# A change to a kernel

A Trainium2 kernel in Tile. Each change is traced through the code before it is run; then its result is given, and at the end why.

## The inputs

From the reference program:

~~~python
D_MODEL = 2048
BATCH = 1
SEQ = 256
DEPTH = 1
DEC_BATCH = 8
DEC_SEQ = 1
PAST_LEN = 2048
PAGE_SIZE = 128
D_MIX = D_MODEL
D_A = D_MIX // 2
D_B = D_MIX - D_A
H_A = 4
DK = D_A // H_A
DV = D_A // H_A
G_B = 8
CONV_W = 3
D_FF = 5504
CHUNK = 64
GATE_CAP = 15.0
EPS = 1e-6
D_IN_TOT = 4 * D_A + 2 * H_A + 3 * D_B
kernel_name = "hymba_mlstm_shortconv_macaron_step"
_drawn_inputs = setup_inputs
def setup_inputs(seed: int = 0) -> dict:
    key = jax.random.key(seed)
    ks = iter(jax.random.split(key, 32))
    f32 = jnp.float32
    def nrm(shape, scale):
        return jax.random.normal(next(ks), shape, f32) * scale
    def gain(shape):
        return 1.0 + nrm(shape, 0.05)
    b_in = jax.random.normal(next(ks), (DEPTH, H_A), f32) * 0.1
    b_fg = 3.0 + jax.random.normal(next(ks), (DEPTH, H_A), f32) * 0.1
    return {
        "x_prompt": nrm((BATCH, SEQ, D_MODEL), 1.0),
        "x_sample": nrm((DEC_BATCH, DEC_SEQ, D_MODEL), 1.0),
        "state_mlstm_C": nrm((DEPTH, DEC_BATCH, H_A, DK, DV), 0.1),
        "state_mlstm_n": nrm((DEPTH, DEC_BATCH, H_A, DK), 0.1),
        "state_mlstm_m": nrm((DEPTH, DEC_BATCH, H_A), 1.0),
        "state_conv": nrm((DEPTH, DEC_BATCH, CONV_W - 1, D_B), 1.0),
        "norm_ffn1": gain((DEPTH, D_MODEL)),
        "ffn1_gate": nrm((DEPTH, D_MODEL, D_FF), D_MODEL ** -0.5),
        "ffn1_up": nrm((DEPTH, D_MODEL, D_FF), D_MODEL ** -0.5),
        "ffn1_down": nrm((DEPTH, D_FF, D_MODEL), D_FF ** -0.5),
        "norm_mix": gain((DEPTH, D_MODEL)),
        "w_in": nrm((DEPTH, D_MODEL, D_IN_TOT), D_MODEL ** -0.5),
        "b_gates": jnp.concatenate([b_in, b_fg], axis=-1),
        "conv_w": nrm((DEPTH, CONV_W, D_B), CONV_W ** -0.5),
        "conv_b": nrm((DEPTH, D_B), 0.02),
        "norm_mlstm": gain((DEPTH, D_A)),
        "norm_conv": gain((DEPTH, D_B)),
        "w_out": nrm((DEPTH, D_MIX, D_MODEL), D_MIX ** -0.5),
        "norm_ffn2": gain((DEPTH, D_MODEL)),
        "ffn2_gate": nrm((DEPTH, D_MODEL, D_FF), D_MODEL ** -0.5),
        "ffn2_up": nrm((DEPTH, D_MODEL, D_FF), D_MODEL ** -0.5),
        "ffn2_down": nrm((DEPTH, D_FF, D_MODEL), D_FF ** -0.5),
        "norm_final": gain((D_MODEL,)),
    }
def setup_inputs(seed=0):
    import zlib
    import numpy as np
    out = dict(_drawn_inputs(seed))
    spreads = {}
    factors = {'conv_b': 4.82, 'norm_mlstm': 3.775, 'norm_ffn2': 3.65}
    for name, (base, spread) in spreads.items():
        noise = np.random.default_rng([zlib.crc32(name.encode()), seed]).standard_normal(out[name].shape)
        drawn = base * np.exp(spread * noise) if base else spread * noise
        out[name] = __import__('jax').numpy.asarray(drawn.astype(out[name].dtype))
    for name, factor in factors.items():
        out[name] = (out[name] * factor).astype(out[name].dtype)
    return out
~~~

## The kernel

This version passes the check below. Parts that the changes do not touch are left out, as marked.

~~~python
from contextlib import ExitStack
import concourse.bass as bass
import concourse.tile as tile
from concourse import mybir
from concourse.masks import make_identity
from concourse._compat import with_exitstack
F32 = mybir.dt.float32
F32R = mybir.dt.float32r
F16 = mybir.dt.float16
AF = mybir.ActivationFunctionType
ALU = mybir.AluOpType
D = 2048
KB = D // 128
SEQ = 256
NS = 8
T = SEQ + NS
DFF = 5504
NFB = DFF // 128
HALVES = (range(0, 22), range(22, NFB))
DA = 1024
NH = 4
HD = 256
EPS = 1e-6
CAP = 15.0
WK = 8
WARM = 8
SW, SX, S3 = 2.0**14, 2.0**8, 2.0**8
SA = {"1": 2.0**9, "2": 2.0**7}
SEEN = 16
SUMS = (2.0**20, 2.0**60)
SQUARES = (2.0, 2.0**29)
NSTAT = 320
FIRST = [(0, 1), (1, 1)] + [(k, 2) for k in range(2, KB, 2)]
V_N1, V_MIX, V_N2, V_FIN = 0, 16, 32, 48
V_ML, V_NC, V_CB, V_CW = 64, 72, 80, 88
NV = 112
Q, K, V, O, GB, GC, XC = (8 * i for i in range(7))
def head_blocks(hd):
    return [p + 2 * hd + i for p in (Q, K, V) for i in range(2)]
def conv_blocks(cb):
    return [GC + cb, XC + cb, GB + cb]
MIX_ORDER = "h0 c0 c1 h1 c2 c3 h2 c4 c5 h3 c6 c7 o0 o1 o2 o3 o4 o5 o6 o7".split()
def mix_blocks(item):
    n = int(item[1])
    return {"h": head_blocks, "c": conv_blocks, "o": lambda ob: [O + ob]}[item[0]](n)
def weight_plan(a):
    plan = []
    def add(key, src, n, m=128):
        parts = -(-n // WK)
        cut = [n * i // parts for i in range(parts + 1)]
        for k0, k1 in zip(cut, cut[1:]):
            plan.append((key, src[:, k0:k1, :], k1 - k0, m, False))
    def ffn(layer, first):
        gu, d = a[f"w{layer}gu"], a[f"w{layer}d"]
        for half, blocks in enumerate(HALVES):
            for j in blocks:
                if j >= first:
                    add((layer, "g", j), gu[j, 0], KB)
                    add((layer, "u", j), gu[j, 1], KB)
            for db in range(KB):
                b0, b1 = blocks[0], blocks[-1] + 1
                add((layer, "d", half, db), d[db][:, b0:b1, :], b1 - b0)
    four = a["w1gu"][0:2].rearrange("j g p k m -> p (j g) k m")
    for k0, n in FIRST:
        plan.append(("four", four[:, :, k0 : k0 + n, :], 4 * n, 128, True))
    ffn("1", 2)
    add("gates", a["wg"], KB, 64)
    for item in MIX_ORDER:
        for b in mix_blocks(item):
            add(("in", b), a["win"][b], KB)
    for db in range(KB):
        add(("out", db), a["wout"][db], KB)
    ffn("2", 0)
    return plan
def hymba_step(tc: tile.TileContext, a: dict):
    with tc.tile_pool(name="verdict", bufs=1) as pool:
        bad = pool.tile([1, 1], mybir.dt.int32, name="bad")
        step(tc, a, bad)
        again = tc.nc.values_load(bad, min_val=0, max_val=1)
    with tc.If(again > 0):
        step(tc, a)
@with_exitstack
def step(ctx: ExitStack, tc: tile.TileContext, a: dict, bad=None):
    nc = tc.nc
    PSUM = bass.MemoryType.PSUM
    half_size = bad is not None
    PART = F16 if half_size else F32R
    sw, sx, s3 = (SW, SX, S3) if half_size else (1.0, 1.0, 1.0)
    sa = SA if half_size else {"1": 1.0, "2": 1.0}
    AHEAD = 5 if half_size else 3
    const = ctx.enter_context(tc.tile_pool(name="const", bufs=1))
    hpool = ctx.enter_context(tc.tile_pool(name="hpool", bufs=1))
    xpool = ctx.enter_context(tc.tile_pool(name="xpool", bufs=1))
    wpool = ctx.enter_context(tc.tile_pool(name="wpool", bufs=3))
    tmp = ctx.enter_context(tc.tile_pool(name="tmp", bufs=2))
    psum = ctx.enter_context(tc.tile_pool(name="psum", bufs=4, space=PSUM))
    vecs = const.tile([128, NV], F32, name="vecs")
    h = []
    hpair = []
    for kb in range(0, KB, 2):
        t = hpool.tile([128, 2, T], F32, name=f"h{kb}", tag=f"h{kb}")
        hpair.append(t)
        h += [t[:, 0, :], t[:, 1, :]]
    bg = const.tile([64, 1], F32, name="bg")
    nc.gpsimd.dma_start(bg, a["bg"])
    ctx.enter_context(tc.manual_schedule())
    nc.scalar.dma_start(h[0], a["xt"][:, 0, :])
    nc.scalar.dma_start(vecs, a["vecs"])
    ones = const.tile([128, 128], F32, name="ones")
    nc.vector.memset(ones, 1.0)
    warm = const.tile([128, 1], F32, name="warm")
    nc.vector.memset(warm, 0.0)
    nc.scalar.copy(warm, warm)
    for _ in range(WARM):
        idle = psum.tile([128, 512], F32, tag="ps", name="idle", bufs=8)
        nc.tensor.matmul(idle[:, :128], ones, ones, start=True, stop=True)
    zeros = const.tile([128, SEQ], F32, name="zeros")
    nc.vector.memset(zeros, 0.0)
    rs, eps = {}, {}
    for n, g in ((D, 1.0 / (sw * sx)), (D, 1.0), (HD, 1.0), (128, 1.0)):
        rs[n, g] = s = (g / (2.0 * n)) ** (1.0 / 3.0)
        eps[n, g] = const.tile([128, 1], F32, name=f"eps{n}_{g}")
        nc.vector.memset(eps[n, g], EPS / (s * s))
    gains = vecs
    if half_size:
        gains = const.tile([128, V_FIN], F32, name="gains")
        nc.vector.tensor_scalar_mul(gains, vecs[:, :V_FIN], sx)
    ident = const.tile([128, 128], F32, name="ident")
    make_identity(nc, ident)
    plan = weight_plan(a)
    ready = []
    def high(dst, src, scale=1.0):
        if half_size or not isinstance(scale, float):
            nc.scalar.activation(dst, src, AF.Copy, scale=scale)
        else:
            nc.scalar.copy(dst, src)
    def low(dst, src, hi, scale=1.0):
        hi = hi if half_size else hi.bitcast(F32)
        if half_size or not isinstance(scale, float):
            nc.vector.scalar_tensor_tensor(
                dst, src, scale, hi, op0=ALU.mult, op1=ALU.subtract
            )
        else:
            nc.vector.tensor_tensor(dst, src, hi, op=ALU.subtract)
    def fetch():
        if not plan:
            return
        key, src, n, m, four = plan.pop(0)
        raw = wpool.tile([128, WK, 128], F32, tag="wraw", name="wraw", bufs=AHEAD + 1)[:, :n, :m]
        dst = raw.rearrange("p (f k) m -> p f k m", f=4) if four else raw
        nc.sync.dma_start(dst, src)
        hi = wpool.tile([128, WK, 128], PART, tag="whi", name="whi", bufs=AHEAD + 1)
        high(hi[:, :n, :m], raw, sw)
        lo = wpool.tile([128, WK, 128], PART, tag="wlo", name="wlo", bufs=AHEAD + 1)
        low(lo[:, :n, :m], raw, hi[:, :n, :m], sw)
        ready.append((key, hi, lo, n))
    seq, agenda = [0], {}
    def at(delta, fn, *args):
        agenda.setdefault(int(seq[0]) + delta, []).append((fn, args))
    def tick(step=None):
        if step is None:
            seq[0] = int(seq[0]) + 1
        else:
            seq[0] += step
        for fn, args in agenda.pop(seq[0], []):
            fn(*args)
    def bank():
        return psum.tile([128, 512], F32, tag="ps", name="ps", bufs=8)
    def three(ps, wh, wl, xk, first, last):
        nc.tensor.matmul(ps, wh, xk[:, 0, :], start=first, stop=False)
        nc.tensor.matmul(ps, wh, xk[:, 1, :], start=False, stop=False)
        nc.tensor.matmul(ps, wl, xk[:, 0, :], start=False, stop=last)
    def product(key, x, order, m=128):
# ... lines 174 to 176 left out
        while k < len(order):
            while plan and len(ready) < AHEAD:
                fetch()
            got, hi, lo, n = ready.pop(0)
# ... lines 181 to 210 left out
    def t264(tag, bufs=2, p=128):
        return tmp.tile([p, T], F32, tag=tag, name=tag, bufs=bufs)
    def split(dst, src, scale):
        high(dst[:, 0, :], src, scale)
        low(dst[:, 1, :], src, dst[:, 0, :], scale)
    stat = squares = None
    stats, norms, verdicts = [], [], []
    if half_size:
        stat = const.tile([128, NSTAT], F32, name="stat")
        nc.gpsimd.memset(stat, 2.0 * SUMS[0])
        squares = const.tile([128, 8], F32, name="squares")
    def watch(ps, rows=None):
        if half_size:
            j = len(stats)
            stats.append(j)
            for r in rows or [slice(0, 128)]:
                nc.vector.tensor_reduce(
                    stat[r, j : j + 1], ps[r, T - SEEN : T], axis=mybir.AxisListType.X,
                    op=ALU.add, apply_absolute_value=True,
                )
    def watch_norm(ssum):
        if half_size:
            j = 2 * len(norms)
            norms.append(j)
            for i, op in enumerate((ALU.min, ALU.add)):
                nc.vector.tensor_reduce(
                    squares[:, j + i : j + i + 1], ssum, axis=mybir.AxisListType.X, op=op
                )
    def judge(x, bounds):
        n = x.shape[-1]
        ok = tmp.tile([128, NSTAT], F32, tag="ok", name="ok", bufs=1)[:, :n]
        nc.vector.tensor_scalar(ok, x, bounds[0], None, op0=ALU.is_ge)
        nc.vector.scalar_tensor_tensor(
            ok, x, bounds[1], ok, op0=ALU.is_le, op1=ALU.mult
        )
        all_ok = const.tile([128, 1], F32, name=f"verdict{len(verdicts)}")
        nc.vector.tensor_reduce(all_ok, ok, axis=mybir.AxisListType.X, op=ALU.min)
        verdicts.append(all_ok)
    def rsqrt(out, ssum, n, g=1.0, later=False):
        s = rs[n, g]
        y = t264("rs_y", 1)
        w = ssum.shape[-1]
        nc.scalar.activation(
            y[:, :w], ssum, AF.Abs_reciprocal_sqrt, bias=eps[n, g], scale=1.0 / (n * s * s)
        )
        def newton():
            q = t264("rs_q", 1)
            nc.vector.scalar_tensor_tensor(
                q[:, :w], y[:, :w], -1.0, y[:, :w], op0=ALU.mult, op1=ALU.mult
            )
            nc.vector.scalar_tensor_tensor(
                q[:, :w], ssum, n * EPS, q[:, :w], op0=ALU.add, op1=ALU.mult
            )
            nc.vector.scalar_tensor_tensor(
                out, q[:, :w], 3.0 * n * s * s, y[:, :w], op0=ALU.add, op1=ALU.mult
            )
        if later:
            return newton
        newton()
    def column_sums(*src):
        ps = bank()[:, : src[0].shape[-1]]
        for i, s in enumerate(src):
            nc.tensor.matmul(ps, ones, s, start=(i == 0), stop=(i == len(src) - 1))
        return ps
    class Norm:
        def __init__(self, tag, col):
            self.tag, self.col, self.x, self.acc = tag, col, [None] * KB, None
        def block(self, kb, by_act=False):
            self.cut(kb)
            self.square(kb, by_act)
        def cut(self, kb):
            x = xpool.tile([128, 2, T], PART, tag=f"x{kb}", name=f"x{self.tag}{kb}")
            split(x, h[kb], gains[:, self.col + kb : self.col + kb + 1])
            self.x[kb] = x
            return x
        def square(self, kb, by_act=False):
            new = self.acc is None
            sq = t264("acc", 1) if new else t264("sq")
            if by_act:
                nc.scalar.activation(sq, h[kb], AF.Square)
            else:
                nc.gpsimd.tensor_tensor(sq, h[kb], h[kb], op=ALU.mult)
            if new:
                self.acc = sq
            else:
                nc.gpsimd.tensor_tensor(self.acc, self.acc, sq, op=ALU.add)
        def finish(self, *rest, last=False):
            self.r = t264("rstd", 1)
            self.ssum = column_sums(self.acc, *rest)
            rsqrt(self.r, self.ssum, D, 1.0 if last else 1.0 / (sw * sx))
            if not last:
                at(2, watch_norm, self.ssum)
    def ffn(layer, norm, done, start=None):
        with tc.tile_pool(name=f"act_{norm.tag}", bufs=1) as apool:
            first = True
            for half, blocks in enumerate(HALVES):
                act = {}
                for i, j in enumerate(blocks):
# ... lines 309 to 328 left out
                    t = apool.tile([128, 2, T], PART, tag=f"a{i}", name=f"a{i}")
# ... lines 330 to 332 left out
                for db in range(KB):
                    ps = product((layer, "d", half, db), act, list(blocks))
                    nc.vector.scalar_tensor_tensor(
                        h[db], ps, 0.5 / (sw * sa[layer]), h[db], op0=ALU.mult, op1=ALU.add
                    )
                    if half == 1:
# ... lines 339 to 341 left out
    def ahead(part):
        k0, n = part
        if k0:
            nc.sync.dma_start(
                hpair[k0 // 2][:, k0 % 2 : k0 % 2 + n, :], a["xt"][:, k0 : k0 + n, :]
            )
        for kb in range(k0, k0 + n):
            n1.block(kb, kb % 2 == 0)
    nm = Norm("m", V_MIX)
    ffn("1", n1, nm.block, lambda: products4(n1.x, ahead))
    n2 = Norm("2", V_N2)
    mix(tc, a, nm, n2, h, dict(
        const=const, tmp=tmp, psum=psum, ident=ident, ones=ones, zeros=zeros, vecs=vecs, bg=bg,
        product=product, split=split, rsqrt=rsqrt, column_sums=column_sums, t264=t264,
        bank=bank, at=at, tick=tick, watch=watch, high=high, low=low, PART=PART, s3=s3,
        out_scale=1.0 / (sw * s3),
    ))
    nf = Norm("f", V_FIN)
    def done(kb):
        gain = vecs[:, V_FIN + kb : V_FIN + kb + 1]
        if kb < KB - 1:
            nf.square(kb)
            nc.scalar.activation(h[kb], h[kb], AF.Copy, scale=gain)
        else:
            sq = t264("sq")
            nc.vector.tensor_tensor(sq, h[kb], h[kb], op=ALU.mult)
            nf.finish(sq, last=True)
            nc.scalar.activation(h[kb], h[kb], AF.Copy, scale=gain)
    early = []
    def judge_early():
        early.append(len(stats))
        judge(stat[:, : early[0]], SUMS)
    if half_size:
        at(2 * NFB + 2 * KB - 8, judge_early)
    ffn("2", n2, done)
# ... lines 377 to 382 left out
    if half_size:
        watch_norm(nf.ssum)
        judge(stat[:, early[0] : len(stats)], SUMS)
        judge(squares, SQUARES)
        ps = bank()[:1, :1]
        for i, v in enumerate(verdicts):
            nc.tensor.matmul(
                ps, v, ones[:, :1], start=(i == 0), stop=(i == len(verdicts) - 1)
            )
        some = const.tile([1, 1], F32, name="some")
        nc.vector.tensor_scalar(some, ps, 128.0 * len(verdicts) - 0.5, None, op0=ALU.is_lt)
        nc.vector.tensor_copy(bad, some)
def mix(tc, a, nm, n2, h, e):
# ... lines 396 to 398 left out
    ident, bg = e["ident"], e["bg"]
    product, split, rsqrt, column_sums, t264 = (
        e["product"], e["split"], e["rsqrt"], e["column_sums"], e["t264"])
    bank, at, tick = e["bank"], e["at"], e["tick"]
    watch, high, low, PART = e["watch"], e["high"], e["low"], e["PART"]
    all_k = range(KB)
    def project(b, out=None, tag="ta"):
        ps = product(("in", b), nm.x, all_k)
        z = out if out is not None else t264(tag)
        nc.vector.tensor_tensor(z, ps, nm.r, op=ALU.mult)
        watch(ps)
        return z
    outer = ExitStack()
    keep = outer.enter_context(tc.tile_pool(name="keep", bufs=1))
    x3 = [None] * 16
    for cb in range(8):
        x3[8 + cb] = keep.tile([128, 2, T], PART, tag=f"yb{cb}", name=f"yb{cb}")
    ha = [keep.tile([128, 2, T], F32, tag=f"ha{i}", name=f"ha{i}") for i in range(NH)]
    inner = ExitStack()
    mp = inner.enter_context(tc.tile_pool(name="mixp", bufs=1))
    psg = product("gates", nm.x, all_k, m=64)
    nm.finish()
    zg = t264("ta", p=64)
    nc.vector.tensor_tensor(zg, psg, nm.r[:64], op=ALU.mult)
    watch(psg, [slice(0, 4), slice(32, 36)])
    bg15 = const.tile([64, 1], F32, name="bg15")
    nc.vector.tensor_scalar_mul(bg15, bg, 1.0 / CAP)
    gl = mp.tile([64, T], F32, name="gl")
    la, lb, lc = (t264(tag, p=64) for tag in ("tb", "tc", "yc"))
    f = slice(32, 64)
    rows = mp.tile([8, 2 * HD + 2], F32, tag="r", name="rows")
    rows = rows[:4, : 2 * SEQ].rearrange("p (j t) -> p j t", j=2)
    drows = tc.dram_tile([4, 2, SEQ], F32, name="drows")
    icol = mp.tile([128, 2, 4], F32, name="icol")
    sm = mp.tile([8, 6, 4], F32, name="sm")
    mi, ms, si, wi, em, rd = (sm[:, i, :] for i in range(6))
    m0 = mp.tile([8, 4], F32, name="m0")
    nc.gpsimd.dma_start(m0, a["m0"])
    buf = mp.tile([128, 8, NS, 2], F32, name="buf")
    nc.gpsimd.dma_start(buf, a["conv0"])
    cvp = mp.tile([128, 8, 2], F32, name="cvp")
    cvs = mp.tile([128, 8, NS, 2], F32, name="cvs")
    def gates_cap():
        nc.scalar.activation(zg, zg, AF.Tanh, bias=bg15, scale=1.0 / CAP)
        nc.vector.tensor_scalar_mul(gl, zg, CAP)
        nc.scalar.activation(la[f], gl[f], AF.Abs)
        nc.scalar.activation(la[f], la[f], AF.Exp, scale=-1.0)
    def gates_log():
        nc.vector.tensor_scalar_add(lb[f], la[f], 2.0)
        nc.vector.reciprocal(lb[f], lb[f])
        nc.vector.tensor_tensor(la[f], la[f], lb[f], op=ALU.mult)
        nc.vector.tensor_tensor(lb[f], la[f], la[f], op=ALU.mult)
        nc.vector.tensor_scalar_mul(lc[f], lb[f], 1.0 / 15.0)
    def gates_series():
        for n in (13, 11, 9, 7, 5, 3):
            nc.vector.scalar_tensor_tensor(
                lc[f], lc[f], 1.0 / n, lb[f], op0=ALU.add, op1=ALU.mult
            )
    def gates_rows():
        nc.vector.scalar_tensor_tensor(lc[f], lc[f], 1.0, la[f], op0=ALU.add, op1=ALU.mult)
        nc.vector.tensor_scalar_min(lb[f], gl[f], 0.0)
        nc.vector.scalar_tensor_tensor(gl[f], lc[f], -2.0, lb[f], op0=ALU.mult, op1=ALU.add)
        nc.vector.tensor_copy(rows[:, 0, :], gl[32:36, :SEQ])
        nc.vector.tensor_tensor_scan(
            rows[:, 1, :], rows[:, 0, :], gl[0:4, :SEQ], 0.0, op0=ALU.add, op1=ALU.max
        )
        nc.gpsimd.dma_start(drows, rows)
        nc.gpsimd.dma_start(a["m_p"], rows[:, 1, SEQ - 1 : SEQ])
    def gates_by_token():
        pst = bank()
        for sb in range(2):
# ... lines 470 to 476 left out
        gs = mp.tile([8, 64], F32, name="gs")
        nc.vector.tensor_copy(gs, pst[:8, 128:192])
        nc.vector.tensor_tensor(mi, gs[:, 32:36], m0, op=ALU.add)
        nc.vector.tensor_tensor(ms, mi, gs[:, 0:4], op=ALU.max)
        nc.vector.tensor_tensor(si, mi, ms, op=ALU.subtract)
        nc.vector.tensor_tensor(wi, gs[:, 0:4], ms, op=ALU.subtract)
        nc.scalar.activation(sm[:, 2:4, :], sm[:, 2:4, :], AF.Exp)
        nc.scalar.activation(em, ms, AF.Exp, scale=-1.0)
        nc.gpsimd.dma_start(a["m_s"], ms)
    for n, fn in enumerate((gates_cap, gates_log, gates_series, gates_rows, gates_by_token)):
        at(n + 1, fn)
    class Head:
        def __init__(self, hd):
            self.hd = hd
            self.n = mp.tile([8, HD], F32, tag="n", name="n")
            nc.gpsimd.dma_start(self.n, a["n0"][:, hd])
            at(4, self.load_decays)
            at(5, self.mask_log_f)
# ... lines 495 to 498 left out
            for n, b in enumerate(head_blocks(hd)):
                t = mp.tile([128, T], F32, tag=f"qkv{n}", name="qkv", bufs=2)
# ... lines 501 to 505 left out
            at(2.5, self.weigh)
            at(3, self.by_token)
            at(3.5, self.keys_values)
            at(4.5, self.outputs)
            at(5, self.size)
            at(5.5, self.invert)
            at(6, self.divide)
            at(6.5, self.state)
            at(7, self.keep_state)
            self.rb, self.c = [], []
            for n in range(4):
                at(1.5 + n if n < 3 else 6, self.sample_state, n)
                at(2.5 + n if n < 3 else 6, self.sample_rows, n)
                at(3.5 + 1.5 * n, self.sample_update, n)
                at(5 + 1.5 * n, self.sample_output, n)
            at(10, self.squares)
            at(11.5, self.norm)
            at(12, self.scale)
        def load_decays(self):
            self.bc = mp.tile([128, 2, SEQ], F32, tag="bc", name="bc", bufs=1)
            nc.gpsimd.dma_start(self.bc, drows[self.hd].partition_broadcast(128))
        def mask_log_f(self):
            self.ex = []
            for sb in range(2):
                w = SEQ - 128 * sb
                x = mp.tile([128, w], F32, tag=f"ex{sb}", name="ex", bufs=2)
                nc.gpsimd.affine_select(
                    x, self.bc[:, 0, 128 * sb :], pattern=[[1, w]], compare_op=ALU.is_gt,
                    fill=0.0, base=0, channel_multiplier=-1,
                )
                self.ex.append(x)
        def decays(self):
            for sb, x in enumerate(self.ex):
                w = SEQ - 128 * sb
                nc.vector.tensor_tensor_scan(
                    x, x, zeros[:, :w], icol[:, sb, self.hd : self.hd + 1],
                    op0=ALU.add, op1=ALU.add,
                )
                nc.vector.tensor_tensor(x, x, self.bc[:, 1, 128 * sb :], op=ALU.subtract)
        def decays_exp(self):
            for x in self.ex:
                nc.scalar.activation(x, x, AF.Exp)
            self.emb = mp.tile([128, SEQ], F32, tag="emb", name="emb", bufs=2)
            nc.scalar.activation(self.emb, self.bc[:, 1, :], AF.Exp, scale=-1.0)
        def mask_decays(self):
            for sb, x in enumerate(self.ex):
                nc.gpsimd.affine_select(
                    x, x, pattern=[[1, SEQ - 128 * sb]], compare_op=ALU.is_ge,
                    fill=0.0, base=0, channel_multiplier=-1,
                )
        def scores(self):
            self.ps = ps = bank()
            for sb in range(2):
                w = SEQ - 128 * sb
                for i in range(2):
                    nc.tensor.matmul(
                        ps[:, 256 * sb : 256 * sb + w],
                        self.k[i][:, 128 * sb : 128 * sb + 128], self.q[i][:, 128 * sb : SEQ],
                        start=(i == 0), stop=(i == 1),
                    )
        def weigh(self):
            self.p = []
            for sb in range(2):
                w = SEQ - 128 * sb
                t = mp.tile([128, w], F32, tag=f"p{sb}", name="p")
                nc.vector.scalar_tensor_tensor(
                    t, self.ps[:, 256 * sb : 256 * sb + w], 1.0 / 16.0, self.ex[sb],
                    op0=ALU.mult, op1=ALU.mult,
                )
                self.p.append(t)
        def by_token(self):
            self.pk, self.pv = pk, pv = bank(), bank()
            for sb in range(2):
                for i in range(2):
                    c = slice(256 * sb + 128 * i, 256 * sb + 128 * i + 128)
                    s = slice(128 * sb, 128 * sb + 128)
                    nc.tensor.transpose(pk[:, c], self.k[i][:, s], ident)
                    nc.tensor.transpose(pv[:, c], self.v[i][:, s], ident)
        def keys_values(self):
            pk, pv = self.pk, self.pv
            self.vt = vt = mp.tile([128, 2, HD + 1], F32, tag="vt", name="vt")
            nc.gpsimd.memset(vt[:, :, HD : HD + 1], 1.0)
            self.kt = kt = mp.tile([128, 2, HD], F32, tag="kt", name="kt")
            for sb in range(2):
                w = SEQ - 128 * sb
                nc.vector.tensor_scalar(
                    kt[:, sb, :], pk[:, 256 * sb : 256 * sb + 256],
                    self.ex[sb][:, w - 1 : w], 1.0 / 16.0, op0=ALU.mult, op1=ALU.mult,
                )
            nc.scalar.copy(vt[:, :, :HD], pv.rearrange("p (s c) -> p s c", s=2))
        def outputs(self):
            self.pn, self.pd = pn, pd = bank(), bank()
            for sb in range(2):
                nc.tensor.matmul(
                    pd[:, 128 * sb : 256], ones, self.p[sb], start=(sb == 0), stop=(sb == 1)
                )
            for eb in range(2):
                for sb in range(2):
                    nc.tensor.matmul(
                        pn[:, 256 * eb + 128 * sb : 256 * eb + 256],
                        self.vt[:, sb, 128 * eb : 128 * eb + 128], self.p[sb],
                        start=(sb == 0), stop=(sb == 1),
                    )
        def size(self):
            self.den = mp.tile([128, SEQ], F32, tag="den", name="den")
            nc.scalar.activation(self.den, self.pd[:, :SEQ], AF.Abs)
        def invert(self):
            nc.vector.tensor_tensor(self.den, self.den, self.emb, op=ALU.max)
            nc.vector.reciprocal(self.den, self.den)
        def divide(self):
            for eb in range(2):
                nc.vector.tensor_tensor(
                    ha[self.hd][:, eb, :SEQ], self.pn[:, 256 * eb : 256 * eb + 256], self.den,
                    op=ALU.mult,
                )
        def state(self):
            self.pc = []
            for db in range(2):
                pc = bank()
                self.pc.append(pc)
                for sb in range(2):
                    nc.tensor.matmul(
                        pc[:, : HD + 1], self.kt[:, sb, 128 * db : 128 * db + 128],
                        self.vt[:, sb, :], start=(sb == 0), stop=(sb == 1),
                    )
        def keep_state(self):
            co = mp.tile([128, 2, HD + 1], F32, tag="co", name="co")
            for db, pc in enumerate(self.pc):
                nc.scalar.copy(co[:, db, :], pc[:, : HD + 1])
            nc.gpsimd.dma_start(a["c_p"][:, self.hd], co)
        def samples(self):
            self.pq = pq = bank()
            for i in range(2):
                nc.tensor.transpose(
                    pq[:8, 128 * i : 128 * i + 128], self.q[i][:, SEQ:T], ident
                )
                nc.tensor.transpose(
                    pq[:8, 256 + 128 * i : 384 + 128 * i], self.k[i][:, SEQ:T], ident
                )
        def sample_vectors(self):
            hd, pq = self.hd, self.pq
            self.vs = vs = mp.tile([128, 2, NS], F32, tag="vs", name="vs", bufs=2)
            for i in range(2):
                nc.gpsimd.tensor_copy(vs[:, i, :], self.v[i][:, SEQ:T])
            r = mp.tile([8, 2 * HD + 2], F32, tag="r", name="r")
            nc.vector.tensor_copy(r[:, :HD], pq[:8, :HD])
            nc.vector.tensor_scalar(
                r[:, HD : 2 * HD], pq[:8, HD : 2 * HD], wi[:, hd : hd + 1], 1.0 / 16.0,
                op0=ALU.mult, op1=ALU.mult,
            )
            nn = self.n
            nc.vector.scalar_tensor_tensor(
                nn, nn, si[:, hd : hd + 1], r[:, HD : 2 * HD], op0=ALU.mult, op1=ALU.add
            )
            junk = mp.tile([128, HD], F32, tag="jk", name="jk")[:8]
            rdh = rd[:, hd : hd + 1]
            nc.vector.scalar_tensor_tensor(
                junk, nn, 1.0, r[:, :HD], op0=ALU.mult, op1=ALU.mult, accum_out=rdh
            )
            nc.vector.tensor_scalar(mi[:, hd : hd + 1], rdh, -1.0, None, op0=ALU.mult)
            nc.vector.tensor_tensor(rdh, rdh, mi[:, hd : hd + 1], op=ALU.max)
            nc.vector.tensor_tensor(rdh, rdh, em[:, hd : hd + 1], op=ALU.max)
            nc.vector.reciprocal(r[:, 2 * HD + 1 : 2 * HD + 2], rdh)
            nc.vector.tensor_copy(r[:, 2 * HD : 2 * HD + 1], si[:, hd : hd + 1])
            self.dr = tc.dram_tile([8, 2 * HD + 2], F32, name=f"dr{hd}")
            nc.gpsimd.dma_start(self.dr, r)
            nc.gpsimd.dma_start(a["n_s"][:, hd], nn)
        def sample_state(self, n):
            c = mp.tile([128, 2, 2, HD], F32, tag="cs", name="cs", bufs=3)
            nc.gpsimd.dma_start(
                c, a["c0"][2 * n : 2 * n + 2, self.hd].rearrange("b p e d -> p b e d")
            )
            self.c.append(c)
        def sample_rows(self, n):
            rb = mp.tile([128, 2, 2 * HD + 2], F32, tag="rb", name="rb", bufs=3)
            nc.gpsimd.dma_start(rb, self.dr[2 * n : 2 * n + 2].partition_broadcast(128))
            self.rb.append(rb)
        def sample_update(self, n):
            rb, c = self.rb[n], self.c[n]
            for b in range(2):
                wk = rb[:, b, HD : 2 * HD]
                vk = mp.tile([128, HD], F32, tag="vk", name="vk", bufs=2)
                for eb, out in enumerate((vk, wk)):
                    nc.scalar.activation(
                        out, wk, AF.Copy, scale=self.vs[:, eb, 2 * n + b : 2 * n + b + 1]
                    )
                nc.scalar.activation(
                    c[:, b], c[:, b], AF.Copy, scale=rb[:, b, 2 * HD : 2 * HD + 1]
                )
                for eb, add in enumerate((vk, wk)):
                    nc.gpsimd.tensor_tensor(c[:, b, eb], c[:, b, eb], add, op=ALU.add)
        def sample_output(self, n):
            rb, c = self.rb[n], self.c[n]
            nc.gpsimd.dma_start(
                a["c_s"][2 * n : 2 * n + 2, self.hd].rearrange("b p e d -> p b e d"), c
            )
            num = mp.tile([128, 2, 2], F32, tag="num", name="num", bufs=2)
            jk = mp.tile([128, HD], F32, tag="jk", name="jk", bufs=1)
            for b in range(2):
                for eb in range(2):
                    nc.vector.scalar_tensor_tensor(
                        jk, c[:, b, eb, :], 1.0, rb[:, b, :HD], op0=ALU.mult, op1=ALU.mult,
                        accum_out=num[:, eb, b : b + 1],
                    )
            for eb in range(2):
                nc.vector.tensor_tensor(
                    ha[self.hd][:, eb, SEQ + 2 * n : SEQ + 2 * n + 2], num[:, eb, :],
                    rb[:, :, 2 * HD + 1], op=ALU.mult,
                )
        def squares(self):
            x = ha[self.hd]
            self.sq, sq1 = t264("rs"), t264("rs_q", 1)
            for i, t in enumerate((self.sq, sq1)):
                nc.gpsimd.tensor_tensor(t, x[:, i, :], x[:, i, :], op=ALU.mult)
            nc.gpsimd.tensor_tensor(self.sq, self.sq, sq1, op=ALU.add)
        def norm(self):
            self.rs = t264("rs")
            self.newton = rsqrt(self.rs, column_sums(self.sq), HD, later=True)
        def scale(self):
            self.newton()
            x, rs = ha[self.hd], self.rs
            for i in range(2):
                nc.vector.tensor_tensor(x[:, i, :], x[:, i, :], rs, op=ALU.mult)
    class Conv:
        def __init__(self, cb):
            self.cb = cb
            self.zc = project(GC + cb, tag="ta")
            self.zx = project(XC + cb, tag="tb")
            at(1, self.inputs)
            at(1.5, self.first_tap)
            at(2, self.other_taps)
            at(3, self.gated)
            at(3.5, self.square)
            at(4.5, self.sums)
            at(5, self.scale)
            at(5.5, self.high)
            at(6, self.low)
            self.zb = project(GB + cb, tag="tc")
        def inputs(self):
            cb, zc, zx = self.cb, self.zc, self.zx
            self.u = u = mp.tile([128, SEQ + 2 + 3 * NS], F32, tag="u", name="u", bufs=2)
            us = u[:, SEQ + 2 :].rearrange("p (b j) -> p b j", j=3)
            nc.gpsimd.memset(u[:, 0:2], 0.0)
            nc.vector.tensor_tensor(u[:, 2 : SEQ + 2], zc[:, :SEQ], zx[:, :SEQ], op=ALU.mult)
            nc.gpsimd.tensor_copy(us[:, :, 0:2], buf[:, cb])
            nc.vector.tensor_tensor(us[:, :, 2], zc[:, SEQ:], zx[:, SEQ:], op=ALU.mult)
            nc.gpsimd.tensor_copy(cvp[:, cb, :], u[:, SEQ : SEQ + 2])
            nc.gpsimd.tensor_copy(cvs[:, cb], us[:, :, 1:3])
            self.y = y = t264("yc")
            self.taps = (
                (y[:, :SEQ], lambda j: u[:, j : j + SEQ]),
                (y[:, SEQ:], lambda j: us[:, :, j]),
            )
        def col(self, j):
            return vecs[:, V_CW + 8 * j + self.cb : V_CW + 8 * j + self.cb + 1]
        def first_tap(self):
            bias = vecs[:, V_CB + self.cb : V_CB + self.cb + 1]
            for dst, tap in self.taps:
                nc.scalar.activation(dst, tap(0), AF.Identity, bias=bias, scale=self.col(0))
        def other_taps(self):
            for dst, tap in self.taps:
                for j in (1, 2):
                    nc.vector.scalar_tensor_tensor(
                        dst, tap(j), self.col(j), dst, op0=ALU.mult, op1=ALU.add
                    )
        def gated(self):
            y = self.y
            nc.vector.tensor_tensor(y, y, self.zb, op=ALU.mult)
        def square(self):
            self.sq = t264("sq")
            nc.scalar.activation(self.sq, self.y, AF.Square)
        def sums(self):
            self.rs = t264("rs")
            self.newton = rsqrt(self.rs, column_sums(self.sq), 128, later=True)
        def scale(self):
            self.newton()
            col = vecs[:, V_NC + self.cb : V_NC + self.cb + 1]
            nc.vector.scalar_tensor_tensor(
                self.y, self.y, col, self.rs, op0=ALU.mult, op1=ALU.mult
            )
        def high(self):
            high(x3[8 + self.cb][:, 0, :], self.y, e["s3"])
        def low(self):
            t = x3[8 + self.cb]
            low(t[:, 1, :], self.y, t[:, 0, :], e["s3"])
    def gate(ob):
        zo = project(O + ob, tag="ta")
        so = t264("tb")
        nc.scalar.activation(so, zo, AF.Sigmoid)
        t = ha[ob // 2][:, ob % 2, :]
        nc.vector.scalar_tensor_tensor(
            t, t, vecs[:, V_ML + ob : V_ML + ob + 1], so, op0=ALU.mult, op1=ALU.mult
        )
    last = len(MIX_ORDER) - 2
    for item in MIX_ORDER[:last]:
        {"h": Head, "c": Conv, "o": gate}[item[0]](int(item[1]))
    nc.gpsimd.dma_start(a["conv_p"], cvp)
    nc.gpsimd.dma_start(a["conv_s"], cvs)
    inner.close()
    with tc.tile_pool(name="x3a", bufs=1, reuse_waits="tile") as x3p:
        def cut(ob):
            x3[ob] = x3p.tile([128, 2, T], PART, tag=f"xa{ob}", name=f"xa{ob}")
            split(x3[ob], ha[ob // 2][:, ob % 2, :], e["s3"])
        tail = [int(item[1]) for item in MIX_ORDER[last:]]
        for ob in range(8):
            if ob not in tail:
# ... lines 812 to 816 left out
        for db in range(KB):
            ps = product(("out", db), x3, order)
            nc.vector.scalar_tensor_tensor(
                h[db], ps, e["out_scale"], h[db], op0=ALU.mult, op1=ALU.add
            )
            n2.block(db)
            watch(ps)
    outer.close()
def _f(x):
    import numpy as np
    return np.ascontiguousarray(x)
def _blocks(w, cols=128):
    k, n = w.shape
    return _f(w.reshape(k // 128, 128, n // cols, cols).transpose(2, 1, 0, 3))
def _cols(v):
    return v.reshape(-1, 128).T
def kernel(**inputs):
# ... lines 834 to 837 left out
    arrays = {}
    x = np.concatenate([i["x_prompt"].reshape(SEQ, D), i["x_sample"].reshape(NS, D)], 0)
    arrays["xt"] = _f(x.T.reshape(KB, 128, T).transpose(1, 0, 2))
    for n in "12":
# ... lines 842 to 860 left out
    arrays["c0"] = _f(
        i["state_mlstm_C"][0].reshape(NS, NH, HD, 2, 128).transpose(0, 1, 4, 3, 2))
    arrays["n0"] = _f(i["state_mlstm_n"][0])
    arrays["m0"] = _f(i["state_mlstm_m"][0])
    arrays["conv0"] = _f(i["state_conv"][0].reshape(NS, 2, 8, 128).transpose(3, 2, 0, 1))
    outs = {
        "yt": (128, KB, T), "c_p": (128, NH, 2, HD + 1), "m_p": (NH, 1), "conv_p": (128, 8, 2),
        "c_s": (NS, NH, 128, 2, HD), "n_s": (NS, NH, HD), "m_s": (NS, NH),
        "conv_s": (128, 8, NS, 2),
    }
    nc = bacc.Bacc("TRN2", target_bir_lowering=False, num_devices=1)
    feed, aps = {}, {}
    for name, arr in arrays.items():
        feed[f"in_{name}"] = arr
        aps[name] = nc.dram_tensor(f"in_{name}", arr.shape, F32, kind="ExternalInput").ap()
    for name, shape in outs.items():
        aps[name] = nc.dram_tensor(f"out_{name}", shape, F32, kind="ExternalOutput").ap()
# ... lines 878 to 882 left out
    cp = o["c_p"].transpose(1, 2, 0, 3).reshape(NH, HD, HD + 1)
    cs = o["c_s"].transpose(0, 1, 4, 3, 2).reshape(NS, NH, HD, HD)
    return (
        _f(y[:SEQ].reshape(1, SEQ, D)),
        _f(y[SEQ:].reshape(NS, 1, D)),
        _f(cp[None, None, :, :, :HD]),
        _f(cp[None, None, :, :, HD]),
        _f(o["m_p"].reshape(1, 1, NH)),
        _f(o["conv_p"].transpose(2, 1, 0).reshape(1, 1, 2, DA)),
        _f(cs[None]),
        _f(o["n_s"][None]),
        _f(o["m_s"][None]),
        _f(o["conv_s"].transpose(2, 3, 1, 0).reshape(1, NS, 2, DA)),
    )
~~~

## The check

Each version is built for the chip and then run in the instruction-level simulator with its race detector on. The run must end, and the outputs must be finite and agree with the reference within bounds. A version can fail by a data race, a semaphore race, a deadlock, NaN or inf, wrong values, a read of memory that it has not written, or a refusal by the build. The simulator fills memory that was never written with NaN and refuses most reads of bytes that still belong to an earlier tile. Tile gives a tile its slot at its first write; tiles of one tag take their slots in the order in which the code first writes them, while other ready work may be reordered; a deadlock over slots is found when the kernel is built.

## Change 1, to the kernel above

~~~diff
--- before.py
+++ after.py
@@ -87,7 +87,7 @@
     PART = F16 if half_size else F32R
     sw, sx, s3 = (SW, SX, S3) if half_size else (1.0, 1.0, 1.0)
     sa = SA if half_size else {"1": 1.0, "2": 1.0}
-    AHEAD = 5 if half_size else 3
+    AHEAD = 5 if half_size else 2
     const = ctx.enter_context(tc.tile_pool(name="const", bufs=1))
     hpool = ctx.enter_context(tc.tile_pool(name="hpool", bufs=1))
     xpool = ctx.enter_context(tc.tile_pool(name="xpool", bufs=1))
@@ -426,7 +426,7 @@
     gl = mp.tile([64, T], F32, name="gl")
     la, lb, lc = (t264(tag, p=64) for tag in ("tb", "tc", "yc"))
     f = slice(32, 64)
-    rows = mp.tile([8, 2 * HD + 2], F32, tag="r", name="rows")
+    rows = mp.tile([8, 2 * HD + 1], F32, tag="r", name="rows")
     rows = rows[:4, : 2 * SEQ].rearrange("p (j t) -> p j t", j=2)
     drows = tc.dram_tile([4, 2, SEQ], F32, name="drows")
     icol = mp.tile([128, 2, 4], F32, name="icol")
@@ -436,8 +436,10 @@
     nc.gpsimd.dma_start(m0, a["m0"])
     buf = mp.tile([128, 8, NS, 2], F32, name="buf")
     nc.gpsimd.dma_start(buf, a["conv0"])
-    cvp = mp.tile([128, 8, 2], F32, name="cvp")
-    cvs = mp.tile([128, 8, NS, 2], F32, name="cvs")
+    ua = mp.tile([128, 8, SEQ + 2 + 3 * NS], F32, name="ua")
+    uas = ua[:, :, SEQ + 2 :].rearrange("p c (b j) -> p c b j", j=3)
+    nc.gpsimd.memset(ua[:, :, 0:2], 0.0)
+    at(2, lambda: nc.gpsimd.tensor_copy(uas[:, :, :, 0:2], buf))
     def gates_cap():
         nc.scalar.activation(zg, zg, AF.Tanh, bias=bg15, scale=1.0 / CAP)
         nc.vector.tensor_scalar_mul(gl, zg, CAP)
@@ -512,13 +514,16 @@
             at(6, self.divide)
             at(6.5, self.state)
             at(7, self.keep_state)
-            self.rb, self.c = [], []
+            self.rb, self.c, self.jk = [], [], {}
             for n in range(4):
-                at(1.5 + n if n < 3 else 6, self.sample_state, n)
-                at(2.5 + n if n < 3 else 6, self.sample_rows, n)
-                at(3.5 + 1.5 * n, self.sample_update, n)
-                at(5 + 1.5 * n, self.sample_output, n)
-            at(10, self.squares)
+                at(1.5 + n if n < 3 else 6.5, self.sample_state, n)
+                at(2.5 + n if n < 3 else 6.5, self.sample_rows, n)
+                at(3.5 + 1.5 * n, self.sample_decay, n)
+                at(4 + 1.5 * n, self.sample_update, n)
+                at(5 + 1.5 * n, self.sample_terms, n)
+                at(5.5 + 1.5 * n, self.sample_output, n)
+            at(10.5, self.squares)
+            at(11, self.add_squares)
             at(11.5, self.norm)
             at(12, self.scale)
         def load_decays(self):
@@ -548,9 +553,9 @@
             self.emb = mp.tile([128, SEQ], F32, tag="emb", name="emb", bufs=2)
             nc.scalar.activation(self.emb, self.bc[:, 1, :], AF.Exp, scale=-1.0)
         def mask_decays(self):
-            for sb, x in enumerate(self.ex):
+            for x in self.ex:
                 nc.gpsimd.affine_select(
-                    x, x, pattern=[[1, SEQ - 128 * sb]], compare_op=ALU.is_ge,
+                    x[:, :128], x[:, :128], pattern=[[1, 128]], compare_op=ALU.is_ge,
                     fill=0.0, base=0, channel_multiplier=-1,
                 )
         def scores(self):
@@ -644,10 +649,7 @@
                 )
         def sample_vectors(self):
             hd, pq = self.hd, self.pq
-            self.vs = vs = mp.tile([128, 2, NS], F32, tag="vs", name="vs", bufs=2)
-            for i in range(2):
-                nc.gpsimd.tensor_copy(vs[:, i, :], self.v[i][:, SEQ:T])
-            r = mp.tile([8, 2 * HD + 2], F32, tag="r", name="r")
+            r = mp.tile([8, 2 * HD + 1], F32, tag="r", name="r")
             nc.vector.tensor_copy(r[:, :HD], pq[:8, :HD])
             nc.vector.tensor_scalar(
                 r[:, HD : 2 * HD], pq[:8, HD : 2 * HD], wi[:, hd : hd + 1], 1.0 / 16.0,
@@ -657,7 +659,7 @@
             nc.vector.scalar_tensor_tensor(
                 nn, nn, si[:, hd : hd + 1], r[:, HD : 2 * HD], op0=ALU.mult, op1=ALU.add
             )
-            junk = mp.tile([128, HD], F32, tag="jk", name="jk")[:8]
+            junk = mp.tile([8, HD], F32, tag="jk8", name="jk8")
             rdh = rd[:, hd : hd + 1]
             nc.vector.scalar_tensor_tensor(
                 junk, nn, 1.0, r[:, :HD], op0=ALU.mult, op1=ALU.mult, accum_out=rdh
@@ -665,9 +667,10 @@
             nc.vector.tensor_scalar(mi[:, hd : hd + 1], rdh, -1.0, None, op0=ALU.mult)
             nc.vector.tensor_tensor(rdh, rdh, mi[:, hd : hd + 1], op=ALU.max)
             nc.vector.tensor_tensor(rdh, rdh, em[:, hd : hd + 1], op=ALU.max)
-            nc.vector.reciprocal(r[:, 2 * HD + 1 : 2 * HD + 2], rdh)
+            nc.vector.reciprocal(rdh, rdh)
+            nc.vector.tensor_scalar(r[:, :HD], r[:, :HD], rdh, None, op0=ALU.mult)
             nc.vector.tensor_copy(r[:, 2 * HD : 2 * HD + 1], si[:, hd : hd + 1])
-            self.dr = tc.dram_tile([8, 2 * HD + 2], F32, name=f"dr{hd}")
+            self.dr = tc.dram_tile([8, 2 * HD + 1], F32, name=f"dr{hd}")
             nc.gpsimd.dma_start(self.dr, r)
             nc.gpsimd.dma_start(a["n_s"][:, hd], nn)
         def sample_state(self, n):
@@ -677,47 +680,49 @@
             )
             self.c.append(c)
         def sample_rows(self, n):
-            rb = mp.tile([128, 2, 2 * HD + 2], F32, tag="rb", name="rb", bufs=3)
+            rb = mp.tile([128, 2, 2 * HD + 1], F32, tag="rb", name="rb", bufs=3)
             nc.gpsimd.dma_start(rb, self.dr[2 * n : 2 * n + 2].partition_broadcast(128))
             self.rb.append(rb)
+        def sample_decay(self, n):
+            rb, c = self.rb[n], self.c[n]
+            for b in range(2):
+                nc.scalar.activation(
+                    c[:, b], c[:, b], AF.Copy, scale=rb[:, b, 2 * HD : 2 * HD + 1]
+                )
         def sample_update(self, n):
             rb, c = self.rb[n], self.c[n]
             for b in range(2):
-                wk = rb[:, b, HD : 2 * HD]
-                vk = mp.tile([128, HD], F32, tag="vk", name="vk", bufs=2)
-                for eb, out in enumerate((vk, wk)):
-                    nc.scalar.activation(
-                        out, wk, AF.Copy, scale=self.vs[:, eb, 2 * n + b : 2 * n + b + 1]
+                col = SEQ + 2 * n + b
+                for eb in range(2):
+                    nc.vector.scalar_tensor_tensor(
+                        c[:, b, eb], rb[:, b, HD : 2 * HD], self.v[eb][:, col : col + 1],
+                        c[:, b, eb], op0=ALU.mult, op1=ALU.add,
                     )
-                nc.scalar.activation(
-                    c[:, b], c[:, b], AF.Copy, scale=rb[:, b, 2 * HD : 2 * HD + 1]
-                )
-                for eb, add in enumerate((vk, wk)):
-                    nc.gpsimd.tensor_tensor(c[:, b, eb], c[:, b, eb], add, op=ALU.add)
-        def sample_output(self, n):
+        def sample_terms(self, n):
             rb, c = self.rb[n], self.c[n]
             nc.gpsimd.dma_start(
                 a["c_s"][2 * n : 2 * n + 2, self.hd].rearrange("b p e d -> p b e d"), c
             )
-            num = mp.tile([128, 2, 2], F32, tag="num", name="num", bufs=2)
-            jk = mp.tile([128, HD], F32, tag="jk", name="jk", bufs=1)
+            self.jk[n] = jk = mp.tile([128, 2, 2, HD], F32, tag="jk", name="jk", bufs=2)
+            nc.vector.tensor_tensor(
+                jk, c, rb[:, :, :HD].unsqueeze(2).to_broadcast([128, 2, 2, HD]), op=ALU.mult
+            )
+        def sample_output(self, n):
             for b in range(2):
+                col = SEQ + 2 * n + b
                 for eb in range(2):
-                    nc.vector.scalar_tensor_tensor(
-                        jk, c[:, b, eb, :], 1.0, rb[:, b, :HD], op0=ALU.mult, op1=ALU.mult,
-                        accum_out=num[:, eb, b : b + 1],
+                    nc.scalar.activation(
+                        self.jk[n][:, b, eb], self.jk[n][:, b, eb], AF.Copy,
+                        accum_out=ha[self.hd][:, eb, col : col + 1],
                     )
-            for eb in range(2):
-                nc.vector.tensor_tensor(
-                    ha[self.hd][:, eb, SEQ + 2 * n : SEQ + 2 * n + 2], num[:, eb, :],
-                    rb[:, :, 2 * HD + 1], op=ALU.mult,
-                )
         def squares(self):
-            x = ha[self.hd]
-            self.sq, sq1 = t264("rs"), t264("rs_q", 1)
-            for i, t in enumerate((self.sq, sq1)):
-                nc.gpsimd.tensor_tensor(t, x[:, i, :], x[:, i, :], op=ALU.mult)
-            nc.gpsimd.tensor_tensor(self.sq, self.sq, sq1, op=ALU.add)
+            self.sq2 = mp.tile([128, 2, T], F32, tag="sq2", name="sq2")
+            nc.scalar.activation(self.sq2, ha[self.hd], AF.Square)
+        def add_squares(self):
+            self.sq = t264("rs")
+            nc.vector.tensor_tensor(
+                self.sq, self.sq2[:, 0, :], self.sq2[:, 1, :], op=ALU.add
+            )
         def norm(self):
             self.rs = t264("rs")
             self.newton = rsqrt(self.rs, column_sums(self.sq), HD, later=True)
@@ -736,21 +741,16 @@
             at(2, self.other_taps)
             at(3, self.gated)
             at(3.5, self.square)
-            at(4.5, self.sums)
-            at(5, self.scale)
-            at(5.5, self.high)
-            at(6, self.low)
+            at(5, self.sums)
+            at(5.5, self.scale)
+            at(6, self.high)
+            at(6.5, self.low)
             self.zb = project(GB + cb, tag="tc")
         def inputs(self):
             cb, zc, zx = self.cb, self.zc, self.zx
-            self.u = u = mp.tile([128, SEQ + 2 + 3 * NS], F32, tag="u", name="u", bufs=2)
-            us = u[:, SEQ + 2 :].rearrange("p (b j) -> p b j", j=3)
-            nc.gpsimd.memset(u[:, 0:2], 0.0)
+            u, us = ua[:, cb], uas[:, cb]
             nc.vector.tensor_tensor(u[:, 2 : SEQ + 2], zc[:, :SEQ], zx[:, :SEQ], op=ALU.mult)
-            nc.gpsimd.tensor_copy(us[:, :, 0:2], buf[:, cb])
             nc.vector.tensor_tensor(us[:, :, 2], zc[:, SEQ:], zx[:, SEQ:], op=ALU.mult)
-            nc.gpsimd.tensor_copy(cvp[:, cb, :], u[:, SEQ : SEQ + 2])
-            nc.gpsimd.tensor_copy(cvs[:, cb], us[:, :, 1:3])
             self.y = y = t264("yc")
             self.taps = (
                 (y[:, :SEQ], lambda j: u[:, j : j + SEQ]),
@@ -799,6 +799,10 @@
     last = len(MIX_ORDER) - 2
     for item in MIX_ORDER[:last]:
         {"h": Head, "c": Conv, "o": gate}[item[0]](int(item[1]))
+    cvp = mp.tile([128, 8, 2], F32, name="cvp")
+    nc.scalar.copy(cvp, ua[:, :, SEQ : SEQ + 2])
+    cvs = mp.tile([128, 8, NS, 2], F32, name="cvs")
+    nc.scalar.copy(cvs, uas[:, :, :, 1:3])
     nc.gpsimd.dma_start(a["conv_p"], cvp)
     nc.gpsimd.dma_start(a["conv_s"], cvs)
     inner.close()
~~~

### Trace

1. The hunks in order.
- `AHEAD` in the full-size pass goes from 3 to 2, so `wraw`, `whi` and `wlo` go from 4 to 3 slots.
- `rows` is 513 wide, tag `r`.
- `cvp` and `cvs` move to the end of the item loop. `ua` [128,8,282] and its view `uas` are new, with a memset and a delayed copy from `buf`.
- The `Head` agenda is retimed, with `sample_decay`, `sample_terms` and `add_squares` new.
- `mask_decays` is narrowed to 128 columns.
- `sample_vectors` loses `vs`, gains tag `jk8`, and scales q by `rdh`.
- `dr` and `rb` are 513 wide.
- The update moves to VectorE, reading `self.v`. `jk` is [128,2,2,256] with two slots. ScalarE sums it into `ha`.
- `squares` uses the new tag `sq2`.
- `Conv` sums, scale, high and low come half a tick later, and `inputs` writes `ua`.
- ScalarE fills `cvp` and `cvs`.

2. Does `AHEAD` of 2 starve the weight stream? `while plan and len(ready) < AHEAD: fetch()` brings `ready` to 2, then `ready.pop(0)` takes one. At most two queued parts plus the one in use are live, which is 3 slots. A 22-block product has three parts, popped singly. `products4` and the rest of `product` are left out. Nothing printed asks for more than one part at once.

3. Does it fit? The full-size pass is the larger: F32R doubles the `x` and `yb` tiles. Bytes per partition, padded to 32:
- `const` 2688 (`vecs` 448, `bg` 32, `ones` 512, `warm` 32, `zeros` 1024, three eps 96, `ident` 512, `bg15` 32).
- `h` 16896, `x` 33792, weights 3·3·4096 = 36864, `tmp` 16·1056 = 16896.
- `keep` 16896 + 8448 = 25344.
- `mixp`: `gl` 1056, `r` 2080, `icol` 32, `sm` 96, `m0` 32, `buf` 512, `ua` 9024, `cvp` 64, `cvs` 512, `n` 1024, `ex` 3072, `qkv` 12672, `bc` 2048, `emb` 2048, `p` 1536, `vt` 2080, `kt` 2048, `den` 1024, `co` 2080, `jk8` 1024, `cs` 12288, `rb` 12384, `jk` 8192, `sq2` 2112, `gs` 256: 79296.

The total is 211776. The Trainium skill (SBUF page) gives about 208 KiB usable, so about 1,000 bytes remain on the printed tiles. The growth in `mixp` is 14784 against 12288 freed by `AHEAD`. The half-size pass saves 16896 in `x` and 8448 in `yb`, so it is smaller even with six weight slots (49152), `stat` and `ok`. Tiles in left-out lines could eat the margin; none is visible.

4. Who writes `ua` before it is read? Columns 0:2 come from the memset at once. `uas[..., 0:2]` comes from the lambda at tick 2, inside the six products of `h0`, and `buf` is filled by a DMA issued earlier. `Conv.inputs` for c0 writes `u[:, 2:258]` and `us[:, :, 2]` later still. `first_tap` for j=0 and `other_taps` for j=1,2 reach columns 0..257 and all three sample slots. Every byte has a writer, and for c7 the inputs run before the loop ends, so the two final ScalarE copies see all eight blocks. The AP of `uas` has three free dims with strides 282, 3, 1, and GpSimd and ScalarE touch only SBUF here.

5. Is the narrowed mask right? For `sb`, local column c is kept where c − p ≥ 0. With p ≤ 127, every c ≥ 128 is kept anyway. The first 128 columns are therefore the whole mask; `ex[1]` has exactly 128.

6. Do agenda entries come in a valid order? For n=0: state 1.5, rows 2.5, decay 3.5, update 4, terms 5, output 5.5. For n=2: rows 4.5, decay 6.5, update 7, terms 8, output 8.5. For n=3: state and rows 6.5, decay 8, update 8.5, terms 9.5, output 10. All keys are halves, and rows always precede decay. `squares` at 10.5 follows the last `ha` write at 10 and `divide` at 6; then 11, 11.5, 12.

7. Can a slot cycle arise? `cs` and `rb` have 3 slots; the fourth tile is written at 6.5, and tile 0 is last used by `sample_terms` at 5, including the DMA to `c_s`. `jk` has 2: jk0 is last read at 5.5, jk2 is written at 8. `self.v` is now read until 8.5; the next head writes the other `qkv` slot, and the one after comes about 24 ticks on. These close.

8. Tag `rs` has two slots shared by Head and Conv. With the head's end at 0, c0 calls `at` after two products: sums at 7, scale at 7.5. For c1 the base is 5: sums at 10, scale at 10.5. The head takes `rs` at 11 and 12, after c1's last read. `rs_y` likewise: c1's newton at 10.5 precedes the norm at 11.5. `yc` lives to 8.5 and 11.5, and c2 first writes at 15. c7's `low` falls at 11.5, before the end at 12.

9. Is the sample arithmetic the same? Formerly c became c·decay + k·v, with `wk` scaled in place for eb=1. Now each eb reads the unchanged `rb[:, b, HD:2*HD]` with `self.v[eb]` at column SEQ+2n+b: same value. q is multiplied by 1/`rdh` after `junk` has used raw q, and `rdh` is inverted in place after both max steps. The scale column 512 exists in width 513. Dividing q first equals dividing the sum later, up to rounding.

10. Are the new operands legal? The `jk` product reads c and the broadcast `rb` (strides 513, 0, 1 over b, e, d), both from partition 0, so no quadrant mismatch. The scalar `self.v` column is a [128,1] pointer. ScalarE `Copy` with `accum_out` is an accumulator output; the Trainium skill (activation tables page) states that it adds results along the free dim. Each call covers 256 elements of one (b, eb), giving one column of `ha`. Whether the accumulator starts afresh is not spelled out there; one instruction per sum is the plain reading, and nothing seeds it.

11. Reads after in-place writes on one engine, such as reciprocal of `rdh` then its use as a scalar, are the hazard the VectorE page warns of. Tile tracks the tile accesses and emits the semaphores, so that closes.

12. No fault is found. The riskiest new access is `sample_output` writing `ha` columns by `accum_out`, closed by the order output at 10, `squares` at 10.5. What remains is the thin margin of about 1,000 bytes with unseen lines, a possible build refusal. The forecast is a pass.

Verdict before the run: it passes the check (chance of passing: 77 in 100).

### Result

The version passed the check.

## Why change 1 passed

A near version read memory that it had not written, or went out of bounds:

~~~text
RuntimeError: Attempt to read data for sbuf tensor r_9467 (id: 1173) accessed memory that's potentially conflicting with
  - a18_7162 (line 329, id: 877)
~~~

From that version to this one:

~~~diff
--- before.py
+++ after.py
@@ -427,5 +427,5 @@
     la, lb, lc = (t264(tag, p=64) for tag in ("tb", "tc", "yc"))
     f = slice(32, 64)
-    rows = mp.tile([8, 2 * HD + 2], F32, tag="r", name="rows")
+    rows = mp.tile([8, 2 * HD + 1], F32, tag="r", name="rows")
     rows = rows[:4, : 2 * SEQ].rearrange("p (j t) -> p j t", j=2)
     drows = tc.dram_tile([4, 2, SEQ], F32, name="drows")
@@ -650,5 +650,5 @@
         def sample_vectors(self):
             hd, pq = self.hd, self.pq
-            r = mp.tile([8, 2 * HD + 2], F32, tag="r", name="r")
+            r = mp.tile([8, 2 * HD + 1], F32, tag="r", name="r")
             nc.vector.tensor_copy(r[:, :HD], pq[:8, :HD])
             nc.vector.tensor_scalar(
@@ -671,5 +671,5 @@
             nc.vector.tensor_scalar(r[:, :HD], r[:, :HD], rdh, None, op0=ALU.mult)
             nc.vector.tensor_copy(r[:, 2 * HD : 2 * HD + 1], si[:, hd : hd + 1])
-            self.dr = tc.dram_tile([8, 2 * HD + 2], F32, name=f"dr{hd}")
+            self.dr = tc.dram_tile([8, 2 * HD + 1], F32, name=f"dr{hd}")
             nc.gpsimd.dma_start(self.dr, r)
             nc.gpsimd.dma_start(a["n_s"][:, hd], nn)
@@ -681,5 +681,5 @@
             self.c.append(c)
         def sample_rows(self, n):
-            rb = mp.tile([128, 2, 2 * HD + 2], F32, tag="rb", name="rb", bufs=3)
+            rb = mp.tile([128, 2, 2 * HD + 1], F32, tag="rb", name="rb", bufs=3)
             nc.gpsimd.dma_start(rb, self.dr[2 * n : 2 * n + 2].partition_broadcast(128))
             self.rb.append(rb)
~~~

The place that could most easily have broken is the row tile `r` in `sample_vectors`. The change replaces `nc.vector.reciprocal(r[:, 2 * HD + 1 : 2 * HD + 2], rdh)` by `nc.vector.reciprocal(rdh, rdh)`, so column 513 loses its only writer. `nc.gpsimd.dma_start(self.dr, r)` still reads the whole tile. The change also narrows `r` to `2 * HD + 1`, or 513 columns. These all have writers before the DMA: `r[:, :HD]`, `r[:, HD : 2 * HD]`, and column 512 from `si`. `dr` and `rb` are narrowed to match, and the reader of column 513, `rb[:, :, 2 * HD + 1]`, is gone.

The near version kept 514 columns. Its message names a read of `r_9467` whose bytes conflict with `a18_7162`, an activation tile whose memory was reused. The message does not name the reading instruction. By elimination it is the DMA to `dr`: `r` is local to `sample_vectors`, and its other reads there cover columns already written. In the original kernel the removed reciprocal filled column 513.

The deciding rule, that most reads of bytes still belonging to an earlier tile are refused, comes from the check's statement and the message. In the near version no printed compute line uses the stale column; a chip run is not run.

The trace in hindsight. The forecast was right, but no step decided it on the real risk. Step 9 came nearest with "The scale column 512 exists in width 513". It did not check that all 513 columns read by the DMA have writers, and step 12 named the `ha` columns as riskiest instead.

Step 8 is false in "c2 first writes at 15": `inputs` only calls `t264("yc")` then; the write is `first_tap`, at 14 + 1.5 = 15.5. Its finding stands.

Step 3's sums recount: 211776, about 1,000 spare. Steps 2 and 3 rested partly on left-out lines; the pass settles the space doubt for this build. Step 10's plain reading of `accum_out` gave accepted values in the simulator; the chip is not run.

To carry over. When a change removes the write of one column of a tile that a DMA copies whole, check that the tile, its DRAM copy and its readers shrink with it, so that every column the DMA reads still has a writer.
